# Two-layer encoder: neighbourhood, grouped-query and memory attention, then a feed-forward block

A Trainium2 kernel in Tile, and a series of changes to it. Each change is traced through the code, then its result is given.

The kernel runs two encoder layers on activations held transposed in `xT`, and most fp32 products are built, as in `mm3`, from three matmuls on high and low halves of their operands. Most weights stream through a two-slot `raw` tag, are split by `emit_split` into four-slot `hi` and `lo` tags, and feed matmuls; matmul outputs lie in PSUM tags `mm`, `sc` and `tr`. Scalar and vector engines read PSUM back into the shared tags `r` (21 slots), `t` (14) and `s` (24). After tracing, `put_in_order` models the whole instruction list with `Course`, picks one order per engine and pins it with `add_manual_dep`. Tile adds its own data, PSUM bank and slot ordering on top, so the pinned orders must agree with it.

## The inputs

The reference program's inputs, by name, type and shape:

~~~text
x: float32 [1, 512, 1024]
mem: float32 [1, 256, 1024]
norm_mix: float32 [2, 1024]
w_in: float32 [2, 1024, 2304]
na_rpb: float32 [2, 8, 15, 31]
gqa_q_norm: float32 [2, 64]
gqa_k_norm: float32 [2, 64]
w_out: float32 [2, 1024, 1024]
norm_mem_q: float32 [2, 1024]
norm_mem_kv: float32 [2, 1024]
w_mem_q: float32 [2, 1024, 512]
w_mem_kv: float32 [2, 1024, 1024]
w_mem_o: float32 [2, 512, 1024]
norm_ffn: float32 [2, 1024]
w_up: float32 [2, 1024, 5632]
conv_w: float32 [2, 3, 5632]
conv_b: float32 [2, 5632]
w_down: float32 [2, 2816, 1024]
norm_final: float32 [1024]
~~~

## The kernel

This version passes the check below. Parts that the changes do not touch are left out, as marked.

~~~python
import re
from contextlib import ExitStack, contextmanager
import numpy as np
import concourse.bass as bass
import concourse.tile as tile
from concourse import mybir
from concourse.masks import make_identity
from concourse._compat import with_exitstack
F32 = mybir.dt.float32
F32R = mybir.dt.float32r
AF = mybir.ActivationFunctionType
ALU = mybir.AluOpType
AX = mybir.AxisListType
PSUM = bass.MemoryType.PSUM
DRAM = bass.MemoryType.DRAM
P = 128
S = 512
D = 1024
DEPTH = 2
GW = 64
ROWS = 8
NB = S // P
KC = D // P
HD = 64
MEMN = 256
MB = MEMN // P
D_FF = 2816
NF = D_FF // P
GROUPS = [(0, 8), (8, 7), (15, 7)]
EPS = 1e-6
BIG = 3.0e38
MASKED = -1.0e30
WIN = [0, 64, 192, 256]
WTYPE = [0, 1, 1, 2]
NA_ORDER = [("q", 0), ("k", 0), ("q", 1), ("k", 1), ("v", 0), ("q", 2), ("k", 2), ("q", 3), ("k", 3), ("v", 1)]
G_MIX, G_MQ, G_MKV, G_FFN, CW, CB = 0, 8, 16, 24, 32, 32 + 6 * NF
NPAR = CB + 2 * NF
GQA_ORDER = ["k", 0, 1, "v", 2, 3]
NA_FILL = 2550
GQA_FILL = [2300] * 16 + [4300, 3600, 3000, 3000]
MEM_FILL = [1, 1, 2, 2, 1, 3, 1, 3, 1, 3, 1]
N_ROWS = 3
LATE = 3600
W_BEHIND, N_RAW, N_W, AHEAD, AHEAD_HELD, N_WARM, N_LATE, N_FIRST = 45, 2, 4, 2, 5, 6, 4, (7, 16)
class InOrder:
    def __init__(self, tc, engine):
        self.tc, self.engine = tc, engine
    def __getattr__(self, name):
        op = getattr(self.engine, name)
        return op
class Counted(InOrder):
    ns = 0.0
    def matmul(self, out, lhsT, rhs, **k):
        n = 1
        for d in rhs.shape[1:]:
            n *= d
        self.ns += max(107.0, (n + 32) / 2.4)
        return self.engine.matmul(out, lhsT, rhs, **k)
class Free:
    def __init__(self, engine):
        self.engine = engine
    def __getattr__(self, name):
        return getattr(self.engine, name)
class PartsView:
    def __init__(self, parts, first):
        self.parts, self.first = parts, first
    def __getitem__(self, i):
        return self.parts[self.first + i]
class Late:
    def __init__(self, pe):
        self.pe, self.todo = pe, []
    def __call__(self, n, fn):
        self.todo.append((self.pe.ns + n * LATE, fn))
    def tick(self):
        now = [e for e in self.todo if e[0] <= self.pe.ns]
        self.todo = [e for e in self.todo if e[0] > self.pe.ns]
        for _, fn in now:
            fn()
    def force(self):
        self.todo.sort(key=lambda e: e[0])
        if self.todo:
            self.todo.pop(0)[1]()
    def flush(self):
        while self.todo:
            self.force()
class Filler:
    def __init__(self, pe, late, *gens):
        self.pe, self.late, self.gens, self.owed, self.gate = pe, late, list(gens), 0.0, None
    def closed(self):
        return not self.gens or self.gate is not None and not self.gate()
    def step(self, n):
        while n > 0 and not self.closed():
            try:
                self.gate = next(self.gens[0])
                n -= 1
                self.late.tick()
            except StopIteration:
                self.gens.pop(0)
    def run(self, ns):
        self.owed += ns
        self.late.tick()
        while self.owed > 0 and not self.closed():
            t = self.pe.ns
            self.step(1)
            self.owed -= self.pe.ns - t
    def finish(self):
        while self.gens:
            while self.closed():
                assert self.late.todo
                self.late.force()
            self.step(1 << 30)
        self.late.flush()
def weave(n, steps, filler, quanta):
    last = max(st[0] for st in steps if st)
    for s in range(n + last):
        pieces = iter(quanta(s))
        for st in steps:
            if st is None:
                filler(next(pieces))
            elif 0 <= s - st[0] < n:
                st[1](s - st[0])
ENGINES = ["PE", "Activation", "DVE", "Pool", "SP"]
E_PE, E_ACT, E_DVE, E_POOL, E_SP = range(5)
PLANS = [
    ((60.0, 300.0, 300.0, 300.0, 0.0), 300, given, margin) for given in ((), (E_SP,)) for margin in (0.0, 40.0, 80.0)
]
HANDOVER, BYTES_PER_NS, LANDING = 40.0, 280.0, 2000.0
class Step:
    __slots__ = ("i", "ins", "engine", "busy", "length", "moved", "inside", "shared", "needs", "frees", "opens", "tiles")
def columns(ap):
    n = 1
    for _, c in ap.ap[1:]:
        n *= c
    return n
def tag_of(tensor):
    return re.sub(r"(_\d+)+$", "", tensor.name)
IN_PSUM = ("mm", "sc", "tr")
def busy_and_length(ins, kind, engine, reads, writes):
    n = max(columns(a) for a in (writes if engine == E_PE else reads + writes))
    if engine == E_PE:
        busy = max(110.0, (n + 32) / 2.4)
        if reads[0].dtype == F32 and not ins.is_transpose:
            busy = 312.0 if n > 64 else 222.0
        return busy, busy + 170.0
    narrow = min(a.ap[0][1] for a in writes) < P
    if engine == E_ACT:
        busy = 68.0 + 0.805 * n if any(tag_of(a.tensor) in IN_PSUM for a in reads) else 85.0 + 0.855 * n
        busy += 105.0 * (n > 1) * sum(columns(a) == 1 for a in reads) + 93.0 * (len(writes) > 1)
        return busy + 110.0 * narrow, busy + 105.0 + 100.0 * (len(writes) > 1)
    wide = sum(columns(a) > 16 for a in reads)
    if engine == E_DVE:
        if kind == "InstCustomDveAnt":
            return 382.0, 540.0
        busy = 64.0 + 1.05 * n
        if n <= 16:
            busy = 130.0
        elif kind == "InstTensorScalarPtr":
            busy = 120.0 + 1.05 * n if wide > 1 else 64.0 + 0.78 * n
        return busy + 100.0 * (narrow and n > 16), busy + 85.0
    if kind in ("InstTensorScalarPtr", "InstTensorCopy"):
        busy = 245.0 + 0.82 * n
    else:
        busy = 480.0 + 145.0 * n if n <= 8 else 120.0 + 2.2 * n
    return busy, busy + 45.0
class Course:
    def __init__(self, tc):
        self.bufs = {tag: m.bufs for p in tc.info.pools for tag, m in p.tag_meta.items()}
        self.steps, self.tag, self.users, self.opened = [], {}, {}, {}
        written, read = {}, {}
        for ins in tc.nc.cur_bb.bb.instructions:
            kind = type(ins).__name__
            if kind == "BassTilePoolBoundary":
                continue
            s = Step()
            s.i, s.ins, s.engine = len(self.steps), ins, ENGINES.index(str(ins.engine).split(".")[-1])
            s.needs, s.frees, s.opens, s.tiles, s.moved, s.inside = set(), set(), [], [], 0, False
            reads = [x.bass_ap for x in ins.ins if getattr(x, "bass_ap", None) is not None]
            writes = [x.bass_ap for x in ins.outs if getattr(x, "bass_ap", None) is not None]
            if kind == "InstDMACopy":
                s.busy = s.length = 450.0
                s.moved = 4
                for _, c in writes[0].ap:
                    s.moved *= c
                s.inside = all(type(a.tensor).__name__ == "Tile" for a in reads + writes)
            elif kind == "InstRegisterMove":
                s.busy = s.length = 50.0
            else:
                s.busy, s.length = busy_and_length(ins, kind, s.engine, reads, writes)
            wide = [a for a in reads if columns(a) > 16]
            s.shared = s.engine == E_POOL or (
                s.engine == E_DVE and len(wide) > 1 and all(tag_of(a.tensor) not in IN_PSUM for a in wide))
            for a, w in [(a, False) for a in reads] + [(a, True) for a in writes]:
                if type(a.tensor).__name__ == "Tile":
                    self.touch(s, a, w, written, read)
            before = self.steps[-1] if self.steps else None
            if before and type(before.ins).__name__ == "InstRegisterMove":
                s.needs.add(before.i)
            s.needs.discard(s.i)
            for x in s.needs:
                self.steps[x].frees.add(s.i)
            self.steps.append(s)
    def touch(self, s, a, writes, written, read):
        t = a.tensor
        row = 1
        for d in t.shape[1:]:
            row *= d
        if t.name not in written:
            tag = self.tag[t.name] = tag_of(t)
            written[t.name] = np.full((-(-t.shape[0] // 32), row), -1, np.int32)
            read[t.name], self.users[t.name] = {}, []
            if self.bufs.get(tag, 1) > 1 or tag == "rep":
                s.opens.append(t.name)
                self.opened.setdefault(tag, []).append(t.name)
        if t.name not in s.tiles:
            s.tiles.append(t.name)
            self.users[t.name].append(s.i)
            s.needs.add(self.users[t.name][0])
        last, readers = written[t.name], read[t.name]
        part = np.zeros(last.shape, bool)
        if self.tag[t.name] in IN_PSUM:
            part[:] = writes = True
        else:
            at = np.array([a.offset % row])
            for step, c in a.ap[1:]:
                at = (at[:, None] + (np.arange(c) * step)[None, :]).ravel()
            p = a.offset // row
            part[p // 32 : (p + a.ap[0][1] - 1) // 32 + 1, at] = True
        s.needs.update(int(x) for x in np.unique(last[part]) if x >= 0)
        if not writes:
            readers[s.i] = readers[s.i] | part if s.i in readers else part
            return
        for x in list(readers):
            if x != s.i and (readers[x] & part).any():
                s.needs.add(x)
                readers[x] = readers[x] & ~part
                if not readers[x].any():
                    del readers[x]
        last[part] = s.i
    def due(self, start):
        later = [[] for _ in self.steps]
        for tag, tiles in self.opened.items():
            for a, b in zip(tiles, tiles[self.bufs[tag]:]):
                first = self.users[b][0]
                for x in self.users[a]:
                    if x < first:
                        later[x].append(first)
        at, now = [0.0] * len(self.steps), 0.0
        for s in self.steps:
            if s.engine == E_PE:
                now = start[s.i]
            at[s.i] = now + 30000.0 * (s.engine != E_PE)
        for s in reversed(self.steps):
            long = HANDOVER + (s.busy + LANDING + s.moved / BYTES_PER_NS if s.moved else s.length)
            for x in s.frees:
                same = self.steps[x].engine == s.engine and not s.moved
                at[s.i] = min(at[s.i], at[x] - (s.busy if same else long))
            for x in later[s.i]:
                at[s.i] = min(at[s.i], at[x] - long)
        return at
    def run(self, due, patience, ahead, given=(), margin=0.0, order=None, rng=None):
        steps = self.steps
        todo = [len(s.needs) for s in steps]
        start, ready, free = [-1.0] * len(steps), [0.0] * len(steps), [0.0] * 5
        taken_in, open_to = [[] for _ in range(5)], [[] for _ in range(5)]
        program = order or [[s.i for s in steps if s.engine == e] for e in range(5)]
        held = range(5) if order else given
        head = [0] * 5
        slow = [1.0] * len(steps) if rng is None else [1.0 + 0.04 * rng.random() * (s.engine != E_PE) for s in steps]
        late = [margin] * len(steps) if rng is None else [80.0 * rng.random() for _ in steps]
        for s in steps:
            if not todo[s.i]:
                open_to[s.engine].append(s.i)
        slots = {tag: [0.0] * b for tag, b in self.bufs.items()}
        left = {t: len(u) for t, u in self.users.items()}
        upto, ends = {tag: 0 for tag in self.opened}, {}
        turn = {t: k for tiles in self.opened.values() for k, t in enumerate(tiles)}
        port = memory = 0.0
        def room(s):
            t = 0.0
            for x in s.opens:
                tag = self.tag[x]
                if not slots[tag] or not order and turn[x] > upto[tag]:
                    return None
                t = max(t, min(slots[tag]))
            return t
        for _ in steps:
            best = None
            for e in range(5):
                while head[e] < len(program[e]) and start[program[e][head[e]]] >= 0:
                    head[e] += 1
                if head[e] == len(program[e]):
                    continue
                if e in held:
                    i = program[e][head[e]]
                    among = (i,) if not todo[i] else ()
                else:
                    reach = program[e][min(head[e] + ahead, len(program[e]) - 1)] if e == E_PE else len(steps)
                    among = [i for i in open_to[e] if i <= reach]
                can = []
                for i in among:
                    t = room(steps[i]) if steps[i].opens else 0.0
                    if t is not None:
                        can.append((max(t, ready[i], free[e]), i))
                if can:
                    soon = min(can)[0] + patience[e]
                    _, t, i = min((due[i] if due and e != E_PE else i, t, i) for t, i in can if t <= soon)
                    if best is None or t < best[0]:
                        best = t, i
            if best is None:
                return None
            t, i = best
            s = steps[i]
            busy = s.busy * slow[i]
            if s.shared:
                if s.engine == E_DVE:
                    busy += max(0.0, port - t)
                port = max(port, t + busy)
            start[i], free[s.engine] = t, t + busy
            end = t + busy + s.length - s.busy + late[i]
            if s.moved:
                end += LANDING + 12.0 * late[i]
                if s.inside:
                    end += s.moved / 90.0
                else:
                    memory = max(memory, t + busy) + s.moved / BYTES_PER_NS
                    end = max(end, memory + LANDING + 12.0 * late[i])
            taken_in[s.engine].append(i)
            open_to[s.engine].remove(i)
            for x in s.opens:
                tag = self.tag[x]
                slots[tag].remove(min(slots[tag]))
                upto[tag] += 1
            for x in s.tiles:
                left[x] -= 1
                ends[x] = max(ends.get(x, 0.0), end)
                if not left[x] and self.tag[x] in slots:
                    slots[self.tag[x]].append(ends[x] + HANDOVER)
            for x in s.frees:
                q = steps[x]
                same = q.engine == s.engine and not s.moved
                ready[x] = max(ready[x], t + (0.0 if s.engine == E_PE else busy) if same else end + HANDOVER)
                todo[x] -= 1
                if not todo[x]:
                    open_to[q.engine].append(x)
        return max(start), start, taken_in
def put_in_order(tc):
    course = Course(tc)
    start, now = [0.0] * len(course.steps), 0.0
    for s in course.steps:
        start[s.i] = now
        now += s.busy * (s.engine == E_PE)
    best = None
    for patience, ahead, given, margin in PLANS:
        at = start
        for _ in range(2):
            r = course.run(course.due(at), patience, ahead, given, margin)
            if r is None:
                break
            at = r[1]
            under = [course.run(None, (0.0,) * 5, 0, order=r[2], rng=np.random.default_rng(n)) for n in range(3)]
            if None in under:
                continue
            mean = sum(u[0] for u in under) / len(under)
            if best is None or mean < best[0]:
                best = mean, r[2]
    order = best[1]
    follows = mybir.DependencyInfo(mybir.DependencyClass.NoSync, mybir.DependencyReason.DATA)
    for engine in order:
        for a, b in zip(engine, engine[1:]):
            tc.add_manual_dep(course.steps[b].ins, course.steps[a].ins.name, follows, reason="put_in_order")
@with_exitstack
def encoder_kernel(ctx: ExitStack, tc: tile.TileContext, t: dict, out: bass.AP):
    nc = tc.nc
    PE, SP = Counted(tc, nc.tensor), InOrder(tc, nc.sync)
    late = Late(PE)
    ACT_IN_ORDER = InOrder(tc, nc.scalar)
    ACT, DVE, POOL = Free(nc.scalar), Free(nc.vector), Free(nc.gpsimd)
    cpool = ctx.enter_context(tc.tile_pool(name="cpool", bufs=1))
    xpool = ctx.enter_context(tc.tile_pool(name="xpool", bufs=1))
    wpool = ctx.enter_context(tc.tile_pool(name="wpool", bufs=N_W))
    rpool = ctx.enter_context(tc.tile_pool(name="rpool", bufs=21))
    tpool = ctx.enter_context(tc.tile_pool(name="tpool", bufs=14))
    spool = ctx.enter_context(tc.tile_pool(name="spool", bufs=24))
    psum = ctx.enter_context(tc.tile_pool(name="psum", bufs=2, space=PSUM))
    @contextmanager
    def behind(n):
        at = tc.cur_priority
        tc.cur_priority = at + n
        yield
        tc.cur_priority = at
    uid = [0]
    def nm(s):
        uid[0] += 1
        return f"{s}_{uid[0]}"
    def rtile(shape, dt=F32R):
        return rpool.tile([P, *shape], dt, tag="r", name=nm("r"), padded_shape=[P, *pad(shape)])
    def pad(shape):
        n = 1
        for s in shape[1:]:
            n *= s
        return [1024 // n, *shape[1:]]
    def rpair():
        hl = rtile((2, S))
        return hl[:, 0, :], hl[:, 1, :]
    def tmp(shape=(S,)):
        return tpool.tile([P, *shape], F32, tag="t", name=nm("t"))
    def small(n):
        return spool.tile([P, n], F32, tag="s", name=nm("s"), padded_shape=[P, 16])
    def ps(tag, bufs):
        return psum.tile([P, S], F32, tag=tag, name=nm(tag), bufs=bufs)
    ps_mm = lambda: ps("mm", 4)
    ps_s = lambda: ps("sc", 2)
    ps_t = lambda: ps("tr", 2)
    f = lambda ap: ap.bitcast(F32)
    plan, raws, ready = [], [], []
    done = [0]
    closed = []
    def raw_tile():
        key, loads, nk, ncol, eng = plan[len(raws)]
        if eng[1:] == "x":
            raw = rtile((nk, ncol), F32)
        else:
            raw = wpool.tile([P, nk, ncol], F32, tag="raw", name=nm("raw"), bufs=N_RAW)
        raws.append(raw)
        return raw, loads
    def emit_raw():
        raw, loads = raw_tile()
        for dst, src in loads:
            SP.dma_start(dst(raw), src)
    def emit_split(act=ACT, cuts=2):
        n = len(ready)
        key, loads, nk, ncol, eng = plan[n]
        raw = raws[n]
# ... lines 434 to 438 left out
        else:
            hi = wpool.tile([P, nk, ncol], F32R, tag="hi", name=nm("hi"))
            lo = wpool.tile([P, nk, ncol], F32R, tag="lo", name=nm("lo"))
        with behind(W_BEHIND if done[0] and key[0] not in ("up", "down") else 0):
            for i in range(cuts):
                k = slice(nk * i // cuts, nk * (i + 1) // cuts)
                act.copy(hi[:, k], raw[:, k])
                (POOL if eng[0] == "P" else DVE).tensor_sub(lo[:, k], raw[:, k], f(hi)[:, k])
        ready.append((hi, lo))
    def get_w(key, ahead=AHEAD):
        n = done[0]
        assert plan[n][0] == key, (plan[n][0], key)
        ahead = n + 1 + ahead
        while ahead < min(len(plan), n + 1 + AHEAD_HELD) and plan[ahead][4][1:] == "r":
            ahead += 1
        while len(ready) < min(len(plan), ahead):
            while len(raws) < min(len(plan), len(ready) + N_RAW):
                emit_raw()
            emit_split()
        while len(raws) < min(len(plan), len(ready) + N_RAW):
            emit_raw()
        done[0] += 1
        w = ready[n]
        ready[n] = None
        return w
    def cols(key, w, k0, nk, c0, ncol, eng="P"):
        src = w[k0 * P : (k0 + nk) * P, c0 : c0 + ncol].rearrange("(k p) c -> p k c", p=P)
        plan.append((key, [(lambda r: r, src)], nk, ncol, eng))
    def plan_up(l, j):
        cols(("up", j, 0), t["w_up"][l], 0, KC, P * j, P)
        cols(("up", j, 1), t["w_up"][l], 0, KC, D_FF + P * j, P)
    def plan_down(l, g):
        for m in range(KC):
            held = l + 1 == DEPTH and g + 1 == len(GROUPS) and m >= 2
            cols(("down", g, m), t["w_down"][l], *GROUPS[g], P * m, P, "Pr" if held else "P")
    def plan_memv(l, g):
        for kh in range(2):
            cols(("memv", g, kh), t["w_mem_kv"][l], 4 * kh, 4, 512 + 256 * g, 256)
    def plan_layer(l):
# ... lines 478 to 485 left out
        for n, g in enumerate(GQA_ORDER):
            c = {"k": 2048, "v": 2176}.get(g)
            cols(("g", g), w_in, 0, KC, 1536 + P * g if c is None else c, P)
        for mp in range(4):
            cols(("outn", mp), w_out, 0, 4, 256 * mp, 256, "P")
# ... lines 491 to 493 left out
        for mp in range(4):
            c = slice(256 * mp, 256 * mp + 256)
            plan.append((("outg", 0, mp), [
                (lambda r: r[0:64], w_out[512:768, c].rearrange("(k p) c -> p k c", p=64)),
                (lambda r: r[64:128], w_out[768:1024, c].rearrange("(k p) c -> p k c", p=64)),
            ], 4, 256, "P"))
            if mp == 0:
# ... lines 501 to 513 left out
    def mm3(ps, ah, al, bh, bl, start, stop):
        PE.matmul(ps, ah, bh, start=start, stop=False)
        PE.matmul(ps, ah, bl, start=False, stop=False)
        PE.matmul(ps, al, bh, start=False, stop=stop)
    def gemm_T(ps, w, ops, ks, first, last, c=slice(0, P)):
        wh, wl = w
        for k in ks:
            mm3(ps, wh[:, k, c], wl[:, k, c], *ops[k], k == first, k == last)
    xT = [xpool.tile([P, S], F32, tag=f"x{c}", name=f"xT{c}") for c in range(KC)]
    par = cpool.tile([P, DEPTH, NPAR], F32, name="par")
    ones = cpool.tile([P, 1], F32, name="ones")
    nc.vector.memset(ones, 1.0)
    FIRST = [0, (0, 0, 2), 1, (1, 0, 2), 2, (0, 2, 4), 3, (1, 2, 4), (2, 0, 4), 4, (0, 4, 8), 5, (1, 4, 8), (2, 4, 8), 6, 7]
    nc.scalar.dma_start(par[:, 0, 0:8], t["par"][:, 0, 0:8])
    first_loads = []
    for n in FIRST:
        if isinstance(n, int):
            SP.dma_start(xT[n], t["xT"][n * P : (n + 1) * P, :])
            continue
        u, k0, k1 = n
        if u == len(first_loads):
            first_loads.append(raw_tile())
        raw, loads = first_loads[u]
        (nc.scalar if u < 2 and k0 == 0 else SP).dma_start(raw[:, k0:k1], loads[0][1][:, k0:k1])
    ACT_IN_ORDER.copy(small(1), ones)
    qkg = cpool.tile([P, DEPTH, 2], F32, name="qkg")
    gfin = cpool.tile([P, KC], F32, name="gfin")
    geps = cpool.tile([P, 2, NB], F32, name="geps")
    def load_parameters():
        SP.dma_start(par[:, 0, 8:], t["par"][:, 0, 8:])
        SP.dma_start(par[:, 1], t["par"][:, 1])
        SP.dma_start(qkg, t["qkg"])
        SP.dma_start(gfin, t["gfin"])
    ident = cpool.tile([P, P], F32, name="ident")
    make_identity(nc, ident)
    pairs = cpool.tile([P, 2], F32, name="pairs")
# ... lines 550 to 552 left out
    mhalf = cpool.tile([P, 16], F32, name="mhalf")
    nc.vector.memset(mhalf, -0.5)
    def rsqrt(src, n, scale, factor=1.0):
        v = small(n)
        DVE.tensor_scalar(v, src, scale * factor, EPS * factor, op0=ALU.mult, op1=ALU.add)
        r = small(n)
        with behind(-40):
            POOL.tensor_tensor(r, v, mhalf[:, :n], op=ALU.pow)
        return r, v
    def row_rep(rstd, n, tag, bufs, copy):
        pr = ps_t()
        for b in range(n):
            PE.matmul(pr[:, b * P : (b + 1) * P], rstd[:, b : b + 1].to_broadcast([P, P]), ident,
                      start=True, stop=True)
        rep = tpool.tile([P, n * P], F32, tag=tag, name=nm(tag), bufs=bufs)
        copy(rep, pr[:, : n * P])
        return rep, pr[:, : n * P]
    class Norm:
        def __init__(self, gcol=None, l=None, cols=slice(0, S)):
            self.gcol, self.l, self.acc, self.last, self.cols, self.n = gcol, l, None, None, cols, cols.stop - cols.start
            if gcol is not None:
                self.hi, self.lo = [xpool.tile([P, KC, S], F32R, tag="xg", name=nm("xg"), bufs=2) for _ in range(2)]
                self.ops = [(self.hi[:, c, :], self.lo[:, c, :]) for c in range(KC)]
        def close(self, c, pm):
            DVE.tensor_add(pm, pm, xT[c])
            DVE.tensor_copy(xT[c], pm)
            closed.append(self.operand(c, src=pm, rank=-25).ins)
            self.square(c)
            if c == KC - 1:
                closed.clear()
        def operand(self, c, act=ACT, src=None, dve=DVE, hi_only=False, lo_only=False, rank=0):
            src = xT[c] if src is None else src
            g = par[:, self.l, self.gcol + c : self.gcol + c + 1]
            hi, lo = self.ops[c]
            e = None if lo_only else act.activation(hi, src, AF.Copy, scale=g)
            if not hi_only:
                with behind(rank):
                    dve.scalar_tensor_tensor(lo, src, g, f(hi), op0=ALU.mult, op1=ALU.subtract)
            return e
        def square(self, c, act=ACT, eng=None):
            sq = tmp((self.n,))
            e = act.activation(sq, xT[c][:, self.cols], AF.Square)
            eng = eng or (POOL if self.gcol is not None and c < KC - 1 else DVE)
            if self.acc is None:
                self.acc = sq
            elif c == KC - 1 and self.gcol is None:
                self.last = sq
            elif c == 1:
                acc = tmp((self.n,))
                eng.tensor_add(acc, self.acc, sq)
# ... lines 603 to 606 left out
        def stat(self, factor=1.0):
            nb = self.n // P
            def sums(sq):
                pv = ps_t()
                for b in range(nb):
                    PE.matmul(pv[:, b : b + 1], sq[:, b * P : b * P + P], ones, start=True, stop=True)
                return pv[:, 0:nb]
            if self.last is None:
                self.rstd, self.var = rsqrt(sums(self.acc), nb, 1.0 / D, factor)
                return
            part, v, self.rstd = small(nb), small(nb), small(nb)
            DVE.tensor_scalar(part, sums(self.acc), 1.0 / D, EPS, op0=ALU.mult, op1=ALU.add)
            DVE.scalar_tensor_tensor(v, sums(self.last), 1.0 / D, part, op0=ALU.mult, op1=ALU.add)
            POOL.tensor_tensor(self.rstd, v, mhalf[:, :nb], op=ALU.pow)
        def spread(self, copy=ACT.copy):
            self.rep, self.psum = row_rep(self.rstd, self.n // P, "rep", 1, copy)
    def split_psum(hi, lo, ps, scale=None):
        if scale is None:
            ACT.copy(hi, ps)
            DVE.tensor_sub(lo, ps, f(hi))
        else:
            ACT.mul(hi, ps, scale)
            DVE.scalar_tensor_tensor(lo, ps, scale, f(hi), op0=ALU.mult, op1=ALU.subtract)
    def normalise(e, sums, col, eng=DVE):
        eng.tensor_scalar(e, e, sums[:, col : col + 1], 1.0, op0=ALU.mult, op1=ALU.mult)
    def fold(out, po, cs, done):
# ... lines 633 to 638 left out
        def split():
            with behind(-60):
                ACT.copy(out[0][:, cs], o32)
                POOL.tensor_sub(out[1][:, cs], o32, f(out[0][:, cs]))
            done()
        late(1, split)
    def split_out(o32):
        hi, lo = rpair()
        ACT.copy(hi, o32)
        POOL.tensor_sub(lo, o32, f(hi))
        return hi, lo
    def load_mem():
        raw = [rtile((4, MEMN), F32) for _ in range(2)]
        for i in range(2):
            SP.dma_start(raw[i], t["memT"][i * 512 : (i + 1) * 512, :].rearrange("(k p) n -> p k n", p=P))
        return raw
# ... lines 655 to 671 left out
    mem_rstd = cpool.tile([P, MB], F32, name="mem_rstd")
    mem_rep = cpool.tile([P, MEMN], F32, name="mem_rep")
    def mem_stat():
        acc = None
        for i in range(KC // 2):
# ... lines 677 to 679 left out
            ACT.activation(sq, sq, AF.Square)
            if acc is None:
                acc = sq
            else:
# ... lines 684 to 687 left out
        for b in range(MB):
            PE.matmul(pv[:, b : b + 1], acc[:, 0, b * P : (b + 1) * P], ones, start=True, stop=True)
        v = small(MB)
        DVE.tensor_scalar(v, pv[:, 0:MB], 1.0 / D, EPS, op0=ALU.mult, op1=ALU.add)
        POOL.tensor_tensor(mem_rstd, v, mhalf[:, :MB], op=ALU.pow)
        yield
        pr = ps_t()
        for b in range(MB):
            PE.matmul(pr[:, b * P : (b + 1) * P], mem_rstd[:, b : b + 1].to_broadcast([P, P]), ident,
                      start=True, stop=True)
        with behind(-30):
            ACT.copy(mem_rep, pr[:, :MEMN])
        yield
    warm = ps_t()
    for _ in range(N_WARM):
        PE.matmul(warm[:, 0:P], ident, ident, start=True, stop=True)
    nn = Norm(G_MIX, 0)
    DVE_IN_ORDER = InOrder(tc, nc.vector)
    for n in FIRST:
        if isinstance(n, int):
            nn.operand(n, ACT_IN_ORDER, dve=DVE_IN_ORDER, hi_only=n == 0)
            continue
        u, k0, k1 = n
        if u == len(ready):
            if plan[u][4][1:] == "r":
                ready.append((rtile((KC, P)), rtile((KC, P))))
            else:
                ready.append(tuple(wpool.tile([P, KC, P], F32R, tag=tag, name=nm(tag)) for tag in ("hi", "lo")))
        raw, (hi, lo) = raws[u], ready[u]
        k = slice(k0, k1)
        if (u, k0) == (0, 0):
# ... lines 719 to 722 left out
        if (u, k0) == (0, 0):
            nn.operand(0, lo_only=True, dve=DVE_IN_ORDER)
        if k1 == KC:
            raws[u] = None
# ... lines 727 to 729 left out
    for l in range(DEPTH):
# ... lines 731 to 733 left out
        def load_bias(p):
            bias[p] = [rtile((4, 256), F32) for _ in range(2)]
            for j in range(2):
                SP.dma_start(bias[p][j][:, 0:3, :], t["bias"][l, 2 * p + j])
        def project_first():
            w, pms = {}, {}
            for u, k0, k1 in ((0, 0, 2), (1, 0, 2), (0, 2, 4), (1, 2, 4), (2, 0, 4), (0, 4, 6),
# ... lines 741 to 743 left out
                if (u, k0) == (0, 0):
                    continue
                if (u, k0) == (1, 0):
                    for v, a, b, k in ((0, 0, 0, 0), (0, 1, 0, 0), (0, 0, 0, 1), (0, 0, 1, 0), (1, 0, 0, 0), (1, 0, 0, 1),
                                       (0, 1, 0, 1), (0, 0, 1, 1), (1, 0, 1, 0), (1, 0, 1, 1), (1, 1, 0, 0), (1, 1, 0, 1)):
                        PE.matmul(pms[v], w[v][a][:, k], xg[k][b], start=(a, b, k) == (0, 0, 0), stop=False)
                    continue
                gemm_T(pms[u], w[u], xg, range(k0, k1), 0, KC - 1)
            closed.clear()
# ... lines 753 to 755 left out
            def evict():
                mix.spread(DVE.tensor_copy)
                for u in range(3):
                    split_qk(*NA_ORDER[u], pms[u])
            late(0.7, evict)
            yield
        qk, held = {}, []
        def project_qk(n, p):
            w = get_w((n, p))
# ... lines 765 to 769 left out
            if (n, p) == ("q", 0):
                mix.stat()
                held.append(pm)
            elif (n, p) == ("k", 0):
                mix.spread()
                split_qk("q", 0, held.pop())
                split_qk("k", 0, pm)
            else:
                split_qk(n, p, pm)
            yield
        def split_qk(n, p, pm):
            if n == "q":
                DVE.scalar_tensor_tensor(pm, pm, HD**-0.5, mix.rep, op0=ALU.mult, op1=ALU.mult)
                st = rtile((2, S))
                qk[n, p] = [st[:, j] for j in range(2)]
                split_q(pm, st)
                return
            DVE.tensor_mul(pm, pm, mix.rep)
            kt = [rtile((2, S)) for _ in range(2)]
            qk[n, p] = [kt[j][:, part] for part in range(2) for j in range(2)]
            split_k(pm, kt, (l, p) == (0, 0))
        def split_k(pm, kt, near):
# ... lines 792 to 800 left out
            def double():
                for k, (r, o) in zip(kt, rows):
                    SP.dma_start(f(k[o]), f(k[r]))
            if not near:
                late(2, double)
        def split_q(pm, st):
            halves = [(st[:, j], slice(64 * j, 64 * j + 64), slice(64 - 64 * j, 128 - 64 * j)) for j in range(2)]
            for v, r, o in halves:
                ACT.copy(v[r], pm[r])
            for v, r, o in halves:
                DVE.tensor_sub(v[o], pm[r], f(v[r]))
# ... lines 812 to 830 left out
        def straddle(vs):
            for dst, src in (
                (vs[2][0:64, 0:2], vs[0][64:128, 0:2]),
                (vs[2][64:128, 0], vs[0][0:64, 1]),
                (vs[2][64:128, 1], vs[1][0:64, 0]),
                (vs[3][0:64, 0], vs[1][64:128, 0]),
                (vs[3][64:128, 0], vs[1][0:64, 1]),
            ):
                SP.dma_start(f(dst), f(src))
# ... lines 840 to 869 left out
        def na_normalise(u):
            es, sums = na[u]
            DVE.reciprocal(sums, sums)
            for j in range(2):
                for i in range(2):
                    if i or j:
                        normalise(es[j][:, i, :], sums, 2 * j + i, POOL)
                    else:
                        ACT.activation(es[j][:, i, :], es[j][:, i, :], AF.Copy, scale=sums[:, 2 * j + i : 2 * j + i + 1])
            na[u] = es
# ... lines 880 to 918 left out
        def gqa_eps():
            for i, e in enumerate((EPS, EPS * HD)):
                DVE.tensor_scalar(geps[:, i], mix.var, e, None, op0=ALU.mult)
# ... lines 922 to 933 left out
        def gqa_v(pm):
            u = tmp()
            DVE.tensor_mul(u, pm, mix.rep)
            def turn():
                tr = ps_t()
                for b in range(NB):
                    PE.transpose(tr[:, b * P : (b + 1) * P], u[:, b * P : (b + 1) * P], ident)
                gvt.append(rtile((NB, 2, P)))
                split_psum(gvt[0][:, :, :, 0:HD], gvt[0][:, :, :, HD:P], tr.rearrange("p (b h d) -> p b h d", b=NB, h=2))
            late(2, turn)
# ... lines 944 to 967 left out
            def rotate(xr, rows):
                POOL.tensor_add(xr, cc, xr)
                late(2, lambda: norm(xr, rows))
            def norm(xr, rows):
                pr = ps_mm()
                for b in range(NB):
                    PE.matmul(pr[:, b * P : (b + 1) * P], rows[:, b * P : (b + 1) * P], ident, start=True, stop=True)
                late(1, lambda: split(xr, pr))
            def split(xr, pr):
                DVE.tensor_mul(pr, xr, pr)
                if g == "k":
                    gk.extend(rtile((2, S)) for _ in range(2))
                    split_k(pr, gk, False)
                else:
                    gq[g] = rtile((2, S))
                    split_q(pr, gq[g])
# ... lines 984 to 1002 left out
        def gqa_normalise(u):
            es, sums = ga[u]
            DVE.reciprocal(sums, sums)
            for j in range(2):
                normalise(es[j], sums, j, POOL)
            ga[u] = es
        def gqa_transpose_p(u):
            es = ga.pop(u)
            ib = u % 2
            if ib == 0:
                w = xpool.tile([P, KC, S], F32R, tag="xg", name=nm("xg"), bufs=2)
# ... lines 1014 to 1040 left out
        def out_na():
            yield lambda: parts[3] is not None
            for m in range(KC):
# ... lines 1044 to 1051 left out
                yield
        def close_rows(n, ops, ready, norm, between):
            w, rows = [], []
            yield lambda: ready(1)
# ... lines 1056 to 1070 left out
            def begin(m):
                if m // 2 == len(w):
                    w.append(get_w(("outg", 0, m // 2)))
                rows.append((ps_mm(), w[m // 2], slice(P * (m % 2), P * (m % 2) + P)))
                gemm_T(*rows[m][:2], ops, range(3), 0, 3, rows[m][2])
# ... lines 1076 to 1126 left out
        def na_quanta(s):
            if l == 0 and s < 7:
                stat.step(1)
            if s >= 5:
                prepare.step(1)
            if s == 3:
                gtab.append(rtile((2, S), F32))
                SP.dma_start(gtab[0], t["rope"])
                gqa_eps()
            return [NA_FILL] * 3
# ... lines 1137 to 1171 left out
        def mem_normalise(u):
            e, sums = ma[u]
            DVE.reciprocal(sums, sums)
            for i in range(2):
                normalise(e[:, i, :], sums, i)
            ma[u] = e
# ... lines 1178 to 1234 left out
        def up_project(j, side):
            pm = ps_mm()
            gemm_T(pm, get_w(("up", j, side)), ffn.ops, range(KC), 0, KC - 1)
            return pm
# ... lines 1239 to 1253 left out
        def up(j):
            up_finish(j, [up_project(j, side) for side in range(2)])
# ... lines 1256 to 1306 left out
            def scale(half, m):
                xc = xT[m][:, 256 * half : 256 * half + 256]
                DVE.tensor_scalar(xc, xc, gfin[:, m : m + 1], 1.0, op0=ALU.mult, op1=ALU.mult)
# ... lines 1310 to 1359 left out
def _head_order():
    return np.arange(HD).reshape(2, 2, HD // 4).transpose(1, 0, 2).reshape(HD)
def _rope_tables():
    tok = np.arange(S)
    col, row = tok // ROWS, tok % ROWS
    pos = np.stack([row, col], axis=-1).astype(np.float32)
    nf = HD // 4
    inv = np.float32(10000.0) ** (-np.arange(nf, dtype=np.float32) / np.float32(nf))
    ang = (pos[:, :, None] * inv.astype(np.float32)).astype(np.float32)
    c, s = np.cos(ang).reshape(S, 2 * nf).T, np.sin(ang).reshape(S, 2 * nf).T
    tab = np.stack([np.concatenate([c, c, c, c]), np.concatenate([s, -s, s, -s])], axis=1)
    return np.ascontiguousarray(tab.astype(np.float32))
def _in_order():
    order = _head_order()
    heads = [1536 + HD * h for p in range(4) for h in (p, p + 4)] + [2048, 2048 + HD]
    return np.concatenate([np.arange(1536), *[h + order for h in heads], np.arange(2176, 2304)])
def _bias_index():
    q = np.arange(P)
    k = np.arange(256)
    ro = (k % ROWS)[None, :] - (q % ROWS)[:, None] + ROWS - 1
    ci = np.empty((P, 3, 256), np.int64)
    for y, (q0, k0) in enumerate(((0, 0), (16, 8), (48, 32))):
        qc, kc = q0 + q // ROWS, k0 + k // ROWS
        s0 = np.clip(qc - 8, 0, GW - 16)[:, None]
        dc = kc[None, :] - qc[:, None]
        ci[:, y] = np.where((kc >= s0) & (kc < s0 + 16), dc + 15, 31)
    return np.broadcast_to(ro[:, None, :], ci.shape), ci
def kernel(**inputs):
# ... lines 1388 to 1390 left out
    L = DEPTH
    def chunks(v):
        return v.reshape(L, -1, P).transpose(2, 0, 1)
    order = _head_order()
    arrays = {
# ... lines 1396 to 1402 left out
        "qkg": np.stack([np.tile(a[n][:, order], 2).T for n in ("gqa_q_norm", "gqa_k_norm")], axis=2),
# ... lines 1404 to 1412 left out
    t = {n[3:]: nc.dram_tensor(n, v.shape, mybir.dt.from_np(v.dtype), kind="ExternalInput").ap() for n, v in arrays.items()}
    out = nc.dram_tensor("out_0", (D, S), F32, kind="ExternalOutput").ap()
# ... lines 1415 to 1421 left out
~~~

## The check

Each version is built for the chip and then run in the instruction-level simulator with its race detector on. The run must end, and the outputs must be finite and agree with the reference within bounds. A version can fail by a data race (a PSUM bank conflict among them), a semaphore race, a deadlock, NaN or inf, wrong values, a read of memory that it has not written, or a refusal by the build. The simulator fills memory that was never written with NaN and refuses most reads of bytes that still belong to an earlier tile. Tile gives a tile its slot at its first write; tiles of one tag take their slots in the order in which the code first writes them, while other ready work may be reordered; a deadlock over slots is found when the kernel is built.

## Change 1, to the kernel above

~~~diff
--- before.py
+++ after.py
@@ -272,16 +272,18 @@
                 open_to[s.engine].append(s.i)
         slots = {tag: [0.0] * b for tag, b in self.bufs.items()}
         left = {t: len(u) for t, u in self.users.items()}
-        upto, ends = {tag: 0 for tag in self.opened}, {}
         turn = {t: k for tiles in self.opened.values() for k, t in enumerate(tiles)}
+        taken, upto, ends = set(), {tag: 0 for tag in self.opened}, {}
         port = memory = 0.0
         def room(s):
             t = 0.0
             for x in s.opens:
                 tag = self.tag[x]
-                if not slots[tag] or not order and turn[x] > upto[tag]:
+                free_at = sorted(slots[tag])
+                spare = 0 if turn[x] <= upto[tag] else 2
+                if len(free_at) <= spare or spare and (self.bufs[tag] <= 4 or s.engine == E_SP):
                     return None
-                t = max(t, min(slots[tag]))
+                t = max(t, free_at[spare])
             return t
         for _ in steps:
             best = None
~~~

`room` now lets a step open a tile ahead of its turn when its tag has over four buffers, two other slots stay free and the engine is not SP, and it applies this rule in replays too. Two things are to be checked: whether the pinned orders allow each tag's first writes in code order, and whether `upto[tag]`, a count, still implies that all earlier tiles are open.

Of the tags printed, only `r` (21), `t` (14) and `s` (24) exceed four buffers, and there `room` now accepts first writes out of turn. Take a `load_bias` tile, an `rtile` that SP opens, and an `st` of `split_qk` that follows it in code and that ACT opens. `room` accepts this plan. ACT runs `ACT.copy(v[r], pm[r])` into `st`, then `act.copy(hi[:, k], raw[:, k])` for the two loaded weights. SP runs the next `raw` load, then the bias load.

Tile gives `r` slots in code order, so `st` waits for the bias load. That load is pinned behind the `raw` load, which wants a third slot where `N_RAW` is 2. Both slots are held until the weight copies run, and those stand behind `st` on ACT. Replays use the same `room` and accept it too.

`upto[tag] += 1` also counts early openings. With turns 0 to 4 open and 7 taken it reads 6, so turn 6 passes while 5 is closed. That second fault needs an early opening first, and early openings alone already allow the circle above: a deadlock.

Verdict: it deadlocks.

Result: the version deadlocked.

~~~text
DeadlockException: Deadlock detected!
Tile raw_53_384 (needed by I-385, InstDMACopy from kernel.py::431) is waiting for a slot of tag 'raw' of pool 'wpool' (bufs=2); all of that tag's slots are held by raw_32_240, raw_41_314.
If the tiles on a line above must be live at the same time, raise bufs= for their tag or give some of them another tag.
  line 1417, in kernel: with tile.TileContext(nc, schedule_with_timeline_sim=True) as tc:
~~~

## Change 2, to the kernel above

This one passes the check and is taken as given; a later change starts from it.

~~~diff
--- before.py
+++ after.py
@@ -272,8 +272,8 @@
                 open_to[s.engine].append(s.i)
         slots = {tag: [0.0] * b for tag, b in self.bufs.items()}
         left = {t: len(u) for t, u in self.users.items()}
-        upto, ends = {tag: 0 for tag in self.opened}, {}
         turn = {t: k for tiles in self.opened.values() for k, t in enumerate(tiles)}
+        taken, upto, ends = set(), {tag: 0 for tag in self.opened}, {}
         port = memory = 0.0
         def room(s):
             t = 0.0
~~~

## Change 3, on top of change 2

~~~diff
--- before.py
+++ after.py
@@ -121,9 +121,7 @@
                 st[1](s - st[0])
 ENGINES = ["PE", "Activation", "DVE", "Pool", "SP"]
 E_PE, E_ACT, E_DVE, E_POOL, E_SP = range(5)
-PLANS = [
-    ((60.0, 300.0, 300.0, 300.0, 0.0), 300, given, margin) for given in ((), (E_SP,)) for margin in (0.0, 40.0, 80.0)
-]
+PLANS = [((0.0, 300.0, 300.0, 300.0, 0.0), 0, (E_PE, E_SP)), ((60.0, 300.0, 300.0, 300.0, 0.0), 400, (E_SP,))]
 HANDOVER, BYTES_PER_NS, LANDING = 40.0, 280.0, 2000.0
 class Step:
     __slots__ = ("i", "ins", "engine", "busy", "length", "moved", "inside", "shared", "needs", "frees", "opens", "tiles")
@@ -214,7 +212,6 @@
         if t.name not in s.tiles:
             s.tiles.append(t.name)
             self.users[t.name].append(s.i)
-            s.needs.add(self.users[t.name][0])
         last, readers = written[t.name], read[t.name]
         part = np.zeros(last.shape, bool)
         if self.tag[t.name] in IN_PSUM:
@@ -257,16 +254,13 @@
             for x in later[s.i]:
                 at[s.i] = min(at[s.i], at[x] - long)
         return at
-    def run(self, due, patience, ahead, given=(), margin=0.0, order=None, rng=None):
+    def run(self, due, patience, ahead, given=()):
         steps = self.steps
         todo = [len(s.needs) for s in steps]
         start, ready, free = [-1.0] * len(steps), [0.0] * len(steps), [0.0] * 5
-        taken_in, open_to = [[] for _ in range(5)], [[] for _ in range(5)]
-        program = order or [[s.i for s in steps if s.engine == e] for e in range(5)]
-        held = range(5) if order else given
+        order, open_to = [[] for _ in range(5)], [[] for _ in range(5)]
+        program = [[s.i for s in steps if s.engine == e] for e in range(5)]
         head = [0] * 5
-        slow = [1.0] * len(steps) if rng is None else [1.0 + 0.04 * rng.random() * (s.engine != E_PE) for s in steps]
-        late = [margin] * len(steps) if rng is None else [80.0 * rng.random() for _ in steps]
         for s in steps:
             if not todo[s.i]:
                 open_to[s.engine].append(s.i)
@@ -279,7 +273,7 @@
             t = 0.0
             for x in s.opens:
                 tag = self.tag[x]
-                if not slots[tag] or not order and turn[x] > upto[tag]:
+                if turn[x] > upto[tag] or not slots[tag]:
                     return None
                 t = max(t, min(slots[tag]))
             return t
@@ -290,46 +284,46 @@
                     head[e] += 1
                 if head[e] == len(program[e]):
                     continue
-                if e in held:
-                    i = program[e][head[e]]
-                    among = (i,) if not todo[i] else ()
-                else:
-                    reach = program[e][min(head[e] + ahead, len(program[e]) - 1)] if e == E_PE else len(steps)
-                    among = [i for i in open_to[e] if i <= reach]
+                reach = len(steps)
+                if e in given:
+                    reach = program[e][head[e]]
+                elif e == E_PE:
+                    reach = program[e][min(head[e] + ahead, len(program[e]) - 1)]
                 can = []
-                for i in among:
-                    t = room(steps[i]) if steps[i].opens else 0.0
-                    if t is not None:
-                        can.append((max(t, ready[i], free[e]), i))
+                for i in open_to[e]:
+                    if i <= reach:
+                        t = room(steps[i]) if steps[i].opens else 0.0
+                        if t is not None:
+                            can.append((max(t, ready[i], free[e]), i))
                 if can:
                     soon = min(can)[0] + patience[e]
-                    _, t, i = min((due[i] if due and e != E_PE else i, t, i) for t, i in can if t <= soon)
+                    _, t, i = min((i if e == E_PE else due[i], t, i) for t, i in can if t <= soon)
                     if best is None or t < best[0]:
                         best = t, i
             if best is None:
                 return None
             t, i = best
             s = steps[i]
-            busy = s.busy * slow[i]
+            busy = s.busy
             if s.shared:
                 if s.engine == E_DVE:
                     busy += max(0.0, port - t)
                 port = max(port, t + busy)
             start[i], free[s.engine] = t, t + busy
-            end = t + busy + s.length - s.busy + late[i]
-            if s.moved:
-                end += LANDING + 12.0 * late[i]
-                if s.inside:
-                    end += s.moved / 90.0
-                else:
-                    memory = max(memory, t + busy) + s.moved / BYTES_PER_NS
-                    end = max(end, memory + LANDING + 12.0 * late[i])
-            taken_in[s.engine].append(i)
+            end = t + busy + s.length - s.busy
+            if s.inside:
+                end += LANDING + s.moved / 90.0
+            elif s.moved:
+                memory = max(memory, end) + s.moved / BYTES_PER_NS
+                end = memory + LANDING
+            order[s.engine].append(i)
             open_to[s.engine].remove(i)
             for x in s.opens:
                 tag = self.tag[x]
                 slots[tag].remove(min(slots[tag]))
-                upto[tag] += 1
+                taken.add(x)
+                while upto[tag] < len(self.opened[tag]) and self.opened[tag][upto[tag]] in taken:
+                    upto[tag] += 1
             for x in s.tiles:
                 left[x] -= 1
                 ends[x] = max(ends.get(x, 0.0), end)
@@ -342,7 +336,7 @@
                 todo[x] -= 1
                 if not todo[x]:
                     open_to[q.engine].append(x)
-        return max(start), start, taken_in
+        return max(start), start, order
 def put_in_order(tc):
     course = Course(tc)
     start, now = [0.0] * len(course.steps), 0.0
@@ -350,20 +344,16 @@
         start[s.i] = now
         now += s.busy * (s.engine == E_PE)
     best = None
-    for patience, ahead, given, margin in PLANS:
+    for patience, ahead, given in PLANS:
         at = start
         for _ in range(2):
-            r = course.run(course.due(at), patience, ahead, given, margin)
+            r = course.run(course.due(at), patience, ahead, given)
             if r is None:
                 break
+            if best is None or r[0] < best[0]:
+                best = r
             at = r[1]
-            under = [course.run(None, (0.0,) * 5, 0, order=r[2], rng=np.random.default_rng(n)) for n in range(3)]
-            if None in under:
-                continue
-            mean = sum(u[0] for u in under) / len(under)
-            if best is None or mean < best[0]:
-                best = mean, r[2]
-    order = best[1]
+    order = best[2]
     follows = mybir.DependencyInfo(mybir.DependencyClass.NoSync, mybir.DependencyReason.DATA)
     for engine in order:
         for a, b in zip(engine, engine[1:]):
~~~

The planner loses its replays, margins and the dependency on a tile's first user, takes two new `PLANS`, advances `upto` through `taken`, and keeps the order with the shortest modelled run. Two things are to be checked: whether each user of a tile still follows the step that opens it, and whether the order kept without a replay can obtain every slot in Tile without a deadlock.

`touch` sets `opens` at the first user in code only. For a split weight that is the copy of half 0 in `act.copy(hi[:, k], raw[:, k])`; the copy of half 1 touches other columns and, without the removed line, needs nothing but its `raw` load. Neither new plan lists ACT in `given`, so ACT's `reach` is `len(steps)`. With four `hi` tiles alive, `room` refuses half 0 and is never called for half 1, which ACT takes first.

Advancing `upto` through `taken` is exact, since `turn[x] > upto[tag]` still refuses early openers. The kept order is merely the one with the least `r[0]`, and its modelled run finished because half 1 was charged no slot.

In Tile, half 1 is the tile's first write and must obtain a `hi` slot on the spot. The four holders await matmuls. PE is stopped before those, at a matmul needing an `mm` slot, with all four in use. Their readers on ACT are pinned later than half 1. ACT waits for PE and PE for ACT: a deadlock.

Verdict: it deadlocks.

Result: the version deadlocked.

~~~text
DeadlockException: Deadlock detected!
Tile hi_180_1122 (needed by I-1126, InstTensorCopy from kernel.py::435) is waiting for a slot of tag 'hi' of pool 'wpool' (bufs=4); all of that tag's slots are held by hi_105_701, hi_120_782, hi_135_868, hi_138_876.
Tile mm_164_1015 (needed by I-1016, InstMatmult from kernel.py::58) is waiting for a slot of tag 'mm' of pool 'psum' (bufs=4); all of that tag's slots are held by mm_145_888, mm_159_968, mm_162_997, mm_163_1005.
If the tiles on a line above must be live at the same time, raise bufs= for their tag or give some of them another tag.
  line 1405, in kernel: with tile.TileContext(nc, schedule_with_timeline_sim=True) as tc:
~~~

## Change 4, to the kernel above

~~~diff
--- before.py
+++ after.py
@@ -218,7 +218,7 @@
         last, readers = written[t.name], read[t.name]
         part = np.zeros(last.shape, bool)
         if self.tag[t.name] in IN_PSUM:
-            part[:] = writes = True
+            part[:] = True
         else:
             at = np.array([a.offset % row])
             for step, c in a.ap[1:]:
~~~

`Course.touch` still marks the whole tile for a PSUM access but no longer treats a PSUM read as a write. Two things are to be checked: whether the orders pinned for reads of one PSUM tile, as of `pm` in `Norm.close`, form no cycle with the order Tile gives same-bank accesses, and whether each PSUM write still needs every earlier read recorded in `readers`.

In `Norm.close`, `pm` is read by `DVE.tensor_copy(xT[c], pm)`, then by an ACT activation. The Trainium skill, "PSUM — Partial Sum Buffer", counts such reads on one bank and quadrant as a collision, and Tile serializes them in code order. `touch` no longer records that order.

`split_q` meets this earlier in the program: two `ACT.copy(v[r], pm[r])`, then two `DVE.tensor_sub`. Of the two copies, the planner now ties the first subtraction to the first alone. For two query tiles A and B it accepts ACT as A copy 1, B copy 1, A copy 2, and DVE as A subtraction 1, then B's scaling of `pm`. In Tile, A subtraction 1 waits for A copy 2, pinned behind B copy 1. That copy needs B's scaling, pinned behind A subtraction 1. Weight copies queued on ACT behind this never run, so both `raw` slots stay held and SP's next load cannot start.

The second place holds. A PSUM read enters `readers` with every element marked, so the next write finds it and runs `s.needs.add(x)`. The missing read order alone deadlocks the build.

Verdict: it deadlocks.

Result: the version deadlocked.

~~~text
DeadlockException: Deadlock detected!
Tile raw_53_384 (needed by I-385, InstDMACopy from kernel.py::429) is waiting for a slot of tag 'raw' of pool 'wpool' (bufs=2); all of that tag's slots are held by raw_32_240, raw_41_314.
If the tiles on a line above must be live at the same time, raise bufs= for their tag or give some of them another tag.
  line 1415, in kernel: with tile.TileContext(nc, schedule_with_timeline_sim=True) as tc:
~~~
